# # Wide matmuls for the last 48 PEER up-projection keys, a vector-engine add of the two halves, new PSUM banks for late routing and a new bank order for the first down-projection key

A Trainium2 kernel in raw Bass, reviewed for correctness before it was run.

## The reference

~~~python
import jax, jax.numpy as jnp
from jax import lax
import numpy as np
D_MODEL = 1024
BATCH = 1
SEQ = 256
DEPTH = 1
N_MEM = 256
D_LRU = D_MODEL // 2
LRU_BLOCKS = 8
LRU_BLOCK_DIM = D_LRU // LRU_BLOCKS
CONV_WIDTH = 4
LRU_C = 8.0
D_ATTN = D_MODEL - D_LRU
ATTN_HEADS = 8
ATTN_HEAD_DIM = D_ATTN // ATTN_HEADS
MOBA_BLOCK = 256
MOBA_TOPK = 3
MOBA_Q_CHUNK = 16
D_IN = 2 * D_LRU + 3 * D_ATTN
CROSS_HEADS = 4
CROSS_HEAD_DIM = D_MODEL // CROSS_HEADS
PEER_KEYS = 128
PEER_EXPERTS = PEER_KEYS * PEER_KEYS
PEER_HEADS = 8
PEER_TOPK = 16
PEER_QDIM = 256
PEER_HALF = PEER_QDIM // 2
PEER_TOKEN_CHUNK = 128
PEER_V_SCALE = 0.5
EPS = 1e-6
NEG = -1e30
kernel_name = "hymba_rglru_moba_peer_block"
def rmsnorm(x, g):
    xf = x.astype(jnp.float32)
    y = xf * lax.rsqrt(jnp.mean(xf * xf, axis=-1, keepdims=True) + EPS)
    return (y * g.astype(jnp.float32)).astype(x.dtype)
def causal_depthwise_conv(x, w, b):
    y = lax.conv_general_dilated(
        x, w[:, None, :], window_strides=(1,), padding=[(CONV_WIDTH - 1, 0)],
        dimension_numbers=('NWC', 'WIO', 'NWC'), feature_group_count=x.shape[-1])
    return y + b
def rg_lru(x, wa, ba, wx, bx, lam):
    B, S, C = x.shape
    xb = x.reshape(B, S, LRU_BLOCKS, LRU_BLOCK_DIM)
    gate_r = jax.nn.sigmoid(jnp.einsum('bsnd,nde->bsne', xb, wa).reshape(B, S, C) + ba)
    gate_i = jax.nn.sigmoid(jnp.einsum('bsnd,nde->bsne', xb, wx).reshape(B, S, C) + bx)
    log_a = (-LRU_C * gate_r.astype(jnp.float32)) * jax.nn.softplus(-lam.astype(jnp.float32))
    a = jnp.exp(log_a)
    b = jnp.sqrt(-jnp.expm1(2.0 * log_a)) * (gate_i * x).astype(jnp.float32)
    def combine(left, right):
        a1, b1 = left
        a2, b2 = right
        return a1 * a2, a2 * b1 + b2
    _, h = lax.associative_scan(combine, (a, b), axis=1)
    return h.astype(x.dtype)
def moba_attention(q, k, v):
    B, S, H, Dh = q.shape
    nb = -(-S // MOBA_BLOCK)
    s_pad = nb * MOBA_BLOCK
    pad = [(0, 0), (0, s_pad - S), (0, 0), (0, 0)]
    q, k, v = (jnp.pad(t, pad).transpose(0, 2, 1, 3) for t in (q, k, v))
    scale = Dh ** -0.5
    k_blocks = k.reshape(B, H, nb, MOBA_BLOCK, Dh)
    v_blocks = v.reshape(B, H, nb, MOBA_BLOCK, Dh)
    k_mean = jnp.mean(k_blocks.astype(jnp.float32), axis=3)
    q_block = jnp.arange(s_pad) // MOBA_BLOCK
    gate = jnp.einsum('bhsd,bhnd->bhsn', q.astype(jnp.float32), k_mean)
    fully_past = jnp.arange(nb)[None, :] < q_block[:, None]
    gate = jnp.where(fully_past, gate, NEG)
    topk = min(MOBA_TOPK, nb)
    _, sel = lax.top_k(gate, topk)
    sel_valid = sel < q_block[:, None]
    gather_blocks = jax.vmap(jax.vmap(lambda blocks, idx: blocks[idx]))
    n_chunks = s_pad // MOBA_Q_CHUNK
    def chunk(c):
        start = c * MOBA_Q_CHUNK
        q_c = lax.dynamic_slice_in_dim(q, start, MOBA_Q_CHUNK, axis=2)
        sel_c = lax.dynamic_slice_in_dim(sel, start, MOBA_Q_CHUNK, axis=2)
        valid_c = lax.dynamic_slice_in_dim(sel_valid, start, MOBA_Q_CHUNK, axis=2)
        flat_sel = sel_c.reshape(B, H, MOBA_Q_CHUNK * topk)
        k_sel = gather_blocks(k_blocks, flat_sel).reshape(B, H, MOBA_Q_CHUNK, topk * MOBA_BLOCK, Dh)
        v_sel = gather_blocks(v_blocks, flat_sel).reshape(B, H, MOBA_Q_CHUNK, topk * MOBA_BLOCK, Dh)
        j = start // MOBA_BLOCK
        k_own = lax.dynamic_index_in_dim(k_blocks, j, axis=2, keepdims=False)
        v_own = lax.dynamic_index_in_dim(v_blocks, j, axis=2, keepdims=False)
        s_past = jnp.einsum('bhqd,bhqkd->bhqk', q_c, k_sel).astype(jnp.float32) * scale
        s_past = jnp.where(jnp.repeat(valid_c, MOBA_BLOCK, axis=-1), s_past, NEG)
        s_own = jnp.einsum('bhqd,bhkd->bhqk', q_c, k_own).astype(jnp.float32) * scale
        q_pos = start + jnp.arange(MOBA_Q_CHUNK)
        k_pos = j * MOBA_BLOCK + jnp.arange(MOBA_BLOCK)
        s_own = jnp.where(k_pos[None, :] <= q_pos[:, None], s_own, NEG)
        p = jax.nn.softmax(jnp.concatenate([s_past, s_own], axis=-1), axis=-1).astype(v.dtype)
        p_past, p_own = p[..., :topk * MOBA_BLOCK], p[..., topk * MOBA_BLOCK:]
        return (jnp.einsum('bhqk,bhqkd->bhqd', p_past, v_sel)
                + jnp.einsum('bhqk,bhkd->bhqd', p_own, v_own))
    out = lax.map(chunk, jnp.arange(n_chunks))
    out = out.transpose(1, 0, 3, 2, 4).reshape(B, s_pad, H, Dh)
    return out[:, :S]
def memory_cross_attention(xn, memn, w_q, w_k, w_v, w_o):
    B, S, _ = xn.shape
    M = memn.shape[1]
    q = (xn @ w_q).reshape(B, S, CROSS_HEADS, CROSS_HEAD_DIM)
    k = (memn @ w_k).reshape(B, M, CROSS_HEADS, CROSS_HEAD_DIM)
    v = (memn @ w_v).reshape(B, M, CROSS_HEADS, CROSS_HEAD_DIM)
    s = jnp.einsum('bshd,bmhd->bhsm', q, k).astype(jnp.float32) * CROSS_HEAD_DIM ** -0.5
    p = jax.nn.softmax(s, axis=-1).astype(v.dtype)
    o = jnp.einsum('bhsm,bmhd->bshd', p, v).reshape(B, S, D_MODEL)
    return o @ w_o
def peer_ffn(xn, w_q, sub_keys, u, v):
    B, S, D = xn.shape
    T = B * S
    t = xn.reshape(T, D)
    q = (t @ w_q).reshape(T, PEER_HEADS, 2, PEER_HALF)
    s = jnp.einsum('thpd,hpnd->thpn', q, sub_keys).astype(jnp.float32)
    s_top, i_top = lax.top_k(s, PEER_TOPK)
    cand_s = (s_top[:, :, 0, :, None] + s_top[:, :, 1, None, :]).reshape(T, PEER_HEADS, PEER_TOPK * PEER_TOPK)
    cand_i = (i_top[:, :, 0, :, None] * PEER_KEYS + i_top[:, :, 1, None, :]).reshape(T, PEER_HEADS, PEER_TOPK * PEER_TOPK)
    best_s, pos = lax.top_k(cand_s, PEER_TOPK)
    ids = jnp.take_along_axis(cand_i, pos, axis=-1).reshape(T, PEER_HEADS * PEER_TOPK)
    gates = jax.nn.softmax(best_s, axis=-1).reshape(T, PEER_HEADS * PEER_TOPK)
    n_chunks = T // PEER_TOKEN_CHUNK
    def chunk(args):
        x_c, ids_c, g_c = args
        act = jax.nn.gelu(jnp.einsum('td,ted->te', x_c, u[ids_c]), approximate=False)
        return jnp.einsum('te,ted->td', g_c.astype(x_c.dtype) * act, v[ids_c])
    y = lax.map(chunk, (t.reshape(n_chunks, PEER_TOKEN_CHUNK, D),
                        ids.reshape(n_chunks, PEER_TOKEN_CHUNK, -1),
                        gates.reshape(n_chunks, PEER_TOKEN_CHUNK, -1)))
    return y.reshape(B, S, D)
def hybrid_layer(x, mem, ln_mix_g, w_in, conv_w, conv_b, lru_wa, lru_ba, lru_wx, lru_bx,
                 lru_lambda, gn_lru_g, gn_attn_g, w_out, ln_cross_g, ln_mem_g, w_cq, w_ck,
                 w_cv, w_co, ln_ffn_g, peer_wq, peer_subkeys, peer_u, peer_v):
    B, S, _ = x.shape
    h = rmsnorm(x, ln_mix_g)
    proj = h @ w_in
    lru_x, lru_gate, q, k, v = jnp.split(
        proj, [D_LRU, 2 * D_LRU, 2 * D_LRU + D_ATTN, 2 * D_LRU + 2 * D_ATTN], axis=-1)
    lru_x = causal_depthwise_conv(lru_x, conv_w, conv_b)
    y_lru = rg_lru(lru_x, lru_wa, lru_ba, lru_wx, lru_bx, lru_lambda) * jax.nn.gelu(lru_gate, approximate=False)
    shp = (B, S, ATTN_HEADS, ATTN_HEAD_DIM)
    y_attn = moba_attention(q.reshape(shp), k.reshape(shp), v.reshape(shp)).reshape(B, S, D_ATTN)
    mixed = jnp.concatenate([rmsnorm(y_lru, gn_lru_g), rmsnorm(y_attn, gn_attn_g)], axis=-1)
    x = x + mixed @ w_out
    x = x + memory_cross_attention(rmsnorm(x, ln_cross_g), rmsnorm(mem, ln_mem_g), w_cq, w_ck, w_cv, w_co)
    x = x + peer_ffn(rmsnorm(x, ln_ffn_g), peer_wq, peer_subkeys, peer_u, peer_v)
    return x
def setup_inputs(seed: int = 0) -> dict:
    key = jax.random.key(seed)
    ks = jax.random.split(key, 32)
    def normal(k, shape, scale):
        return jax.random.normal(k, shape, jnp.float32) * scale
    def gain(k, shape):
        return 1.0 + normal(k, shape, 0.02)
    L = DEPTH
    u_a = jax.random.uniform(ks[8], (L, D_LRU), jnp.float32, minval=0.9, maxval=0.999)
    p_a = u_a ** (1.0 / LRU_C)
    lru_lambda = jnp.log(p_a) - jnp.log1p(-p_a)
    return {
        "x": normal(ks[0], (BATCH, SEQ, D_MODEL), 1.0),
        "mem": normal(ks[1], (BATCH, N_MEM, D_MODEL), 1.0),
        "ln_mix_g": gain(ks[2], (L, D_MODEL)),
        "w_in": normal(ks[3], (L, D_MODEL, D_IN), D_MODEL ** -0.5),
        "conv_w": normal(ks[4], (L, CONV_WIDTH, D_LRU), CONV_WIDTH ** -0.5),
        "conv_b": normal(ks[5], (L, D_LRU), 0.01),
        "lru_wa": normal(ks[6], (L, LRU_BLOCKS, LRU_BLOCK_DIM, LRU_BLOCK_DIM), LRU_BLOCK_DIM ** -0.5),
        "lru_ba": normal(ks[7], (L, D_LRU), 0.01),
        "lru_wx": normal(ks[9], (L, LRU_BLOCKS, LRU_BLOCK_DIM, LRU_BLOCK_DIM), LRU_BLOCK_DIM ** -0.5),
        "lru_bx": normal(ks[10], (L, D_LRU), 0.01),
        "lru_lambda": lru_lambda,
        "gn_lru_g": gain(ks[11], (L, D_LRU)),
        "gn_attn_g": gain(ks[12], (L, D_ATTN)),
        "w_out": normal(ks[13], (L, D_MODEL, D_MODEL), D_MODEL ** -0.5),
        "ln_cross_g": gain(ks[14], (L, D_MODEL)),
        "ln_mem_g": gain(ks[15], (L, D_MODEL)),
        "w_cq": normal(ks[16], (L, D_MODEL, D_MODEL), D_MODEL ** -0.5),
        "w_ck": normal(ks[17], (L, D_MODEL, D_MODEL), D_MODEL ** -0.5),
        "w_cv": normal(ks[18], (L, D_MODEL, D_MODEL), D_MODEL ** -0.5),
        "w_co": normal(ks[19], (L, D_MODEL, D_MODEL), D_MODEL ** -0.5),
        "ln_ffn_g": gain(ks[20], (L, D_MODEL)),
        "peer_wq": normal(ks[21], (L, D_MODEL, PEER_HEADS * PEER_QDIM), D_MODEL ** -0.5),
        "peer_subkeys": normal(ks[22], (L, PEER_HEADS, 2, PEER_KEYS, PEER_HALF), PEER_HALF ** -0.5),
        "peer_u": normal(ks[23], (L, PEER_EXPERTS, D_MODEL), D_MODEL ** -0.5),
        "peer_v": normal(ks[24], (L, PEER_EXPERTS, D_MODEL), PEER_V_SCALE),
        "ln_final_g": gain(ks[25], (D_MODEL,)),
    }
def reference(x, mem, ln_mix_g, w_in, conv_w, conv_b, lru_wa, lru_ba, lru_wx, lru_bx,
              lru_lambda, gn_lru_g, gn_attn_g, w_out, ln_cross_g, ln_mem_g, w_cq, w_ck,
              w_cv, w_co, ln_ffn_g, peer_wq, peer_subkeys, peer_u, peer_v, ln_final_g):
    for l in range(DEPTH):
        x = hybrid_layer(x, mem, ln_mix_g[l], w_in[l], conv_w[l], conv_b[l], lru_wa[l], lru_ba[l],
                         lru_wx[l], lru_bx[l], lru_lambda[l], gn_lru_g[l], gn_attn_g[l], w_out[l],
                         ln_cross_g[l], ln_mem_g[l], w_cq[l], w_ck[l], w_cv[l], w_co[l],
                         ln_ffn_g[l], peer_wq[l], peer_subkeys[l], peer_u[l], peer_v[l])
    return rmsnorm(x, ln_final_g)
_drawn_inputs = setup_inputs
def setup_inputs(seed=0):
    import zlib
    import numpy as np
    out = dict(_drawn_inputs(seed))
    spreads = {}
    factors = {'lru_ba': 8.0,
     'lru_bx': 6.934,
     'gn_lru_g': 2.789,
     'ln_cross_g': 7.406,
     'ln_mem_g': 6.05,
     'ln_final_g': 7.841,
     'ln_ffn_g': 8.0}
    for name, (base, spread) in spreads.items():
        noise = np.random.default_rng([zlib.crc32(name.encode()), seed]).standard_normal(out[name].shape)
        drawn = base * np.exp(spread * noise) if base else spread * noise
        out[name] = __import__('jax').numpy.asarray(drawn.astype(out[name].dtype))
    for name, factor in factors.items():
        out[name] = (out[name] * factor).astype(out[name].dtype)
    return out
~~~

## The kernel before

This version passed the check below.

Parts that the change does not touch are left out, as marked.

~~~python
from contextlib import ExitStack
import concourse.bass as bass
from concourse import mybir
F32 = mybir.dt.float32
F32R = mybir.dt.float32r
U32 = mybir.dt.uint32
ALU = mybir.AluOpType
ACT = mybir.ActivationFunctionType
X = mybir.AxisListType.X
XY = mybir.AxisListType.XY
ds = bass.ds
P = 128
T, D = 256, 1024
TT, DC = T // P, D // P
LC = 4
HEADS, DH = 8, 64
CHEADS, CDH = 4, 256
PH, TOPK, KEYS = 8, 16, 128
CONV = 4
EPS = 1e-6
NEG = -1e30
LOWEST = -3.0e38
WCOL = 256
PAR = {}
# ... lines 25 to 29 left out
NPAR = _at
UNITS = ([("w_in", WCOL * i, "cols") for i in range(8)] + [("w_in", WCOL * i, "rows") for i in range(8, 10)]
# ... lines 32 to 36 left out
NU = len(UNITS)
WRAW = 4
POOL_LOW = (U_CQ, U_PQ)
ACT_SCALED = ((2, 1), (3, 0))
DVE_EVAC = set(range(U_OUT, U_CV3)) | set(range(U_CO, U_PQ))
GRP = 4
NS, NSA = 48, 32
NSB = NS - NSA
DT = T - NS
HT = 64
OT = P - HT - NS
NGRP = OT // GRP
WT = P + HT
NDA, NDB = NSA * PH * TOPK // P, NSB * PH * TOPK // P
NSD = NDA + NDB
ACTB = 8
DUMP = 8
XR2_KEY = KEYS - 16
FMA0, NVG = 12, 3
NZERO = 6
WBK = 2
NWB = KEYS // WBK
SETS = ((0, 0, 64, 8), (0, 64, 64, 8), (1, 0, 32, 4), (1, 32, 32, 4))
BATCHES = ((0, 0, 1), (0, 1, 3), (0, 3, 5), (0, 5, PH), (1, 0, 3), (1, 3, PH))
EARLY = 2
PARTS0 = 14
HALVES = 0
WEAVE = 92
ROUTE0 = 95
def build(nc, x, mem, par, wa, wx, w, keys_t, u_t, v, wmap, adump, sgate, sidx, xres, out):
    ctx = ExitStack()
    with ctx:
        base = 16512
        def at(name, off, shape, dt=F32):
            return nc.alloc_sbuf_tensor_at(name, [P] + shape, dt, offset=base + off)
        def sem(name):
            return ctx.enter_context(nc.semaphore(name))
        K = 1024
        act_s = at("act_s", 0, [KEYS, NS])
        act_w = at("act_w", 24 * K, [KEYS, DT])
        vg = at("vg", 0, [NVG, D])
        acc_s = at("acc_s", 12 * K, [2, D])
        fin = at("fin", 24 * K, [DC, T])
        ysq = at("ysq", 32 * K, [DC, T])
        xr = at("xr", 128 * K, [TT, D])
        xt = at("xt", 136 * K, [DC, 2, T], F32R)
        raw = at("raw", 152 * K, [2, 2, D])
        hl = at("hl", 168 * K, [2, 2, D], F32R)
# ... lines 85 to 149 left out
        qt, ktt = lru[:, 6], lru[:, 7]
        def flat(ap):
            return ap.rearrange("p a b -> p (a b)")
        bank = [ctx.enter_context(nc.psum_tensor(f"bank{i}", [P, 512], F32)) for i in range(4, 8)]
        acc = ctx.enter_context(nc.psum_tensor("acc", [P, 4, 512], F32))
        SS, RS = 0, 16
        ND = 32
        SP = 48
        QS = 96
        WARM = 104
        GS = 72
# ... lines 161 to 176 left out
            "s_scores", "s_att_max", "s_att_exp", "s_att_probs", "s_att_transposed", "s_att_probs_t", "s_att_pv", "s_att_out"))
        s_cl = sem("s_cross_low")
        s_ks, s_ke, s_rt, s_ge, s_gr = (sem(n) for n in (
            "s_key_scores", "s_key_rows", "s_routed", "s_gate_exp", "s_gates"))
        s_zero = sem("s_zeroed")
        s_sca = [sem(f"s_scattered{i}") for i in range(len(SETS))]
        s_kt, s_kte = sem("s_key_cols_mm"), sem("s_key_cols")
        s_oi, s_ojq, s_oja, s_gm, s_gw, s_fx = (sem(n) for n in (
            "s_onehot_i", "s_sq_distance", "s_onehot_j", "s_route_mm", "s_route_placed", "s_late_gelu_used"))
        s_wb = [sem(f"s_wmap{i}") for i in range(2)]
        s_wbp = [sem(f"s_wmap_first{i}") for i in range(2)]
        s_A = sem("s_weighed")
        s_raw = [sem(f"s_raw{i}") for i in range(4)]
        s_uh, s_ul, s_um, s_ua = (sem(n) for n in ("s_u_high", "s_u_low", "s_u_mm", "s_u_gelu"))
        s_ad, s_ws, s_fma, s_al = (sem(n) for n in ("s_act_dumped", "s_sparse_weights", "s_sparse_fma", "s_al_sums"))
        s_stg, s_sst, s_sbk, s_ix = (sem(n) for n in (
            "s_sparse_staged", "s_sparse_stored", "s_sparse_back", "s_sparse_index"))
        s_ag = [sem(f"s_act_gathered{i}") for i in range(-(-NSD // ACTB))]
        s_vg = [sem(f"s_v_rows{i}") for i in range(NVG)]
        s_ysp = sem("s_y_sparse")
        s_vh, s_vl, s_Wh, s_Wl, s_vm = (sem(n) for n in ("s_v_high", "s_v_low", "s_a_high", "s_a_low", "s_v_mm"))
        s_ya, s_fs, s_ss, s_fd, s_fin = (sem(n) for n in ("s_y_added", "s_fin_squares", "s_fin_sums", "s_fin_dev", "s_fin"))
        s_fg, s_frc, s_fb, s_outa = (sem(n) for n in ("s_fin_gain", "s_fin_reciprocal", "s_fin_broadcast", "s_out_act"))
        def pcol(name, c, n=1):
            o = PAR[name][0] + c
            return pars[:, o:o + n]
        def rows(ap):
            return ap.rearrange("(t p) d -> p t d", p=P)
        wd = {n: a.rearrange("(c p) n -> p c n", p=P) for n, a in w.items()}
        vd = v.rearrange("(i q j) d -> q i j d", i=KEYS, j=2)
        SCB, TRB, OUB = 0, 2, 3
# ... lines 208 to 212 left out
        def wevac(eng, u):
            if u in (U_CV3 - 1, U_PQ - 1):
                eng.wait_ge(s_res, TT if u < U_CQ else 2 * TT)
            elif u in DVE_EVAC:
                eng.wait_ge(s_wevd, sum(1 for k in DVE_EVAC - {U_CV3 - 1} if k <= u))
            else:
                eng.wait_ge(s_weva, sum(1 for k in range(u + 1) if k not in DVE_EVAC))
        def norm_count(n, t):
            return TT * n + t + 1 + (n > 1)
        def part_key(n):
            return -(-3 * (n - PARTS0 + 1) // 2) - 1
        def set_ranks(ap, k):
            o = PH * sum(nr for _, _, _, nr in SETS[:k])
            return ap[:, o:o + PH * SETS[k][3]].rearrange("p (h r) -> p h r", h=PH)
        def batch_key(b):
            t, h0, h1 = BATCHES[b]
            return part_key(4 * (PH * t + h1) - 1)
        def eslot(k, part, second):
            return (hl[:, 0], hl[:, 1], hl2, hl3v if second else hl3u)[k][:, part]
        wz = wmap.rearrange("(p a n) o -> p a (n o)", p=P, n=512)
        wm = wmap.rearrange("(i j t) o -> i j (t o)", i=KEYS, t=WT)
        def ubank(j):
            return bank[j % 4] if j < WEAVE else bank[j % 2]
        def group_token(g):
            return HT + OT - GRP * (g + 1)
        def wslots(p):
            return (whl if p % 4 < 2 else whl2)[:, 2 * (p % 2):2 * (p % 2) + 2]
        def fma_step(c):
            return FMA0 + c * (KEYS - 4 - FMA0) // NSD
        fin_dev, fin_rec = stat[:, 106:106 + TT], stat[:, 108:108 + TT]
        def vbank(c):
            return acc[:, c] if c < 4 else bank[c - 4]
        SPARSE = ((P - NS, NSA, 0, NDA), (P - NSB, NSB, NDA, NDB))
        def placed(j):
            return GRP * max(0, min(NGRP, (j - ROUTE0) // 2 + 1))
        block = ctx.enter_context(nc.Block())
        @block.sync
        def _(sp):
# ... lines 251 to 282 left out
            def dump(j0, j1):
                sp.wait_ge(s_ua, j1)
                sp.dma_start(ad[:, j0:j1], act_s[:, j0:j1]).then_inc(s_ad, 16)
            for j in range(4, KEYS):
                sp.wait_ge(s_ul, j - 3)
# ... lines 288 to 317 left out
            for j in range(4, KEYS):
# ... lines 319 to 322 left out
                if j == XR2_KEY:
                    sp.wait_ge(s_um, KEYS)
                    sp.dma_start(xr2[:], rows(xres)).then_inc(s_xr2, 16)
                if j % 2 and (j + 3) // 2 < NWB:
# ... lines 327 to 333 left out
        def _(pool):
            nc.gpsimd.memset(bd[:].rearrange("p a b c -> p (a b c)"), 0.0).then_inc(s_const, 1)
            nc.gpsimd.memset(zeros[:], 0.0).then_inc(s_const, 1)
            nc.gpsimd.memset(ident[:], 0.0).then_inc(s_pool, 1)
            nc.gpsimd.memset(mask[:], 0.0).then_inc(s_pool, 1)
            pool.wait_ge(s_pool, 2)
# ... lines 340 to 345 left out
            nc.gpsimd.iota(iota[:], pattern=[[1, P]], base=0, channel_multiplier=0,
                           allow_small_or_imprecise_dtypes=True).then_inc(s_const, 1)
            nc.gpsimd.memset(ones[:], 1.0).then_inc(s_const, 1)
            for t in range(TT):
                nc.gpsimd.iota(tcol[:, t:t + 1], pattern=[[1, 1]], base=P * t, channel_multiplier=1,
                               allow_small_or_imprecise_dtypes=True).then_inc(s_const, 1)
            nc.gpsimd.memset(tcol[:, 3:4], EPS).then_inc(s_const, 1)
            nc.gpsimd.memset(cx[:, :, 0:CONV - 1], 0.0).then_inc(s_const, 1)
            def add(dst, src):
                return nc.gpsimd.tensor_tensor(dst, dst, src, ALU.add)
            pool.wait_ge(s_gss, 1)
            add(r_[:, 0], r_[:, 1]).then_inc(s_gad, 1)
            add(r_[:, 2], r_[:, 3]).then_inc(s_gad, 1)
            pool.wait_ge(s_gad, 2)
            add(r_[:, 0], r_[:, 2]).then_inc(s_gad, 1)
            for c in range(1, LC):
                pool.wait_ge(s_gss, 1 + c + 1)
                pool.wait_ge(s_gad, 2 + c)
                add(i_[:, 0], i_[:, c]).then_inc(s_gad, 1)
            for u in POOL_LOW:
                pool.wait_ge(s_wh, u + 1)
# ... lines 367 to 369 left out
            for b, (t, h0, h1) in enumerate(BATCHES):
                pool.wait_ge(s_gr, b + 1)
                for h in range(h0, h1):
                    for k in (2 * t, 2 * t + 1):
# ... lines 374 to 376 left out
                        for r in range(nr):
                            nc.gpsimd.indirect_dma_start(
                                out=wmap, out_offset=bass.IndirectOffsetOnAxis(ap=set_ranks(widx, k)[:, h, r:r + 1], axis=0),
                                in_=set_ranks(gate, k)[:, h, r:r + 1], in_offset=None, compute_op=ALU.add).then_inc(s_sca[k], 16)
            for k, (_, _, _, nr) in enumerate(SETS):
                pool.wait_ge(s_sca[k], 16 * nr * PH)
# ... lines 383 to 400 left out
        def _(act):
            def w_high(u):
                act.wait_ge(s_wr[u % WRAW], 16 * (u // WRAW + 1))
                if u >= 2:
                    act.wait_ge(s_wmm, u - 1)
                nc.scalar.activation(wsp[:, u % 2, 0], wraw[:, u % WRAW], ACT.Copy).then_inc(s_wh, 1)
            def unit(u):
                if u + 2 < NU:
# ... lines 409 to 426 left out
            def split0(c0, c1):
                return nc.scalar.activation(wsp[:, 0, 0, c0:c1], wraw[:, 0, c0:c1], ACT.Copy)
            def t_high(k, gain, dst, c0=0, c1=DC):
                for c in range(c0, c1):
                    if c % 2 == 0:
# ... lines 432 to 434 left out
            def unit_dst(u):
                def cols(dst, u0):
                    return lambda k: dst[:, 2 * (u - u0) + k]
                def token_rows(dst, u0):
                    return lambda k: dst[:, k, WCOL * (u - u0):WCOL * (u - u0) + WCOL]
                if u < U_GATE:
# ... lines 441 to 491 left out
            act.wait_ge(s_weva, 4)
            nc.scalar.activation(gel[:], gel[:], ACT.Gelu).then_inc(s_at, 1)
            act.wait_ge(s_b2, 1)
            nc.scalar.activation(th_[:], th_[:], ACT.Sqrt, scale=-1.0).then_inc(s_sqr, 1)
            def group_high(c):
                src, gain = (a_, "gn_lru") if c < LC else (ya, "gn_attn")
                nc.scalar.activation(mixt[:, c, 0], src[:, c % LC], ACT.Copy, scale=pcol(gain, c % LC)).then_inc(s_gh, 1)
            def softmax_exp(n, scale, widths, src):
                slot = n % 2
# ... lines 501 to 508 left out
            def probs_t(n, cols):
                slot = n % 2
                act.wait_ge(s_pt, n + 1)
                if n >= 2:
                    act.wait_ge(s_pv, n - 1)
                nc.scalar.activation(ptr[:, slot, 0:cols], bank[TRB][:, 0:cols], ACT.Copy).then_inc(s_pe, 1)
            def head_group(c):
                act.wait_ge(s_pve, 2 * c + 2)
# ... lines 517 to 558 left out
            def after_norm(u, k, gain):
# ... lines 560 to 562 left out
                t_high(k, gain, xt)
                nc.scalar.activation(wsp[:, u % 2, 0, 4:8], wraw[:, (u + 2) % WRAW, 4:8], ACT.Copy).then_inc(s_wh, 1)
            residual_units(U_OUT, 2)
            after_norm(U_CV3, 2, "ln_cross")
# ... lines 567 to 570 left out
            def cross_out(h):
                act.wait_ge(s_pv, HEADS + h + 1)
                nc.scalar.activation(oct_[:, 2 * h:2 * h + 2, 0], bank[OUB][:].rearrange("p (c t) -> p c t", c=2),
                                     ACT.Copy).then_inc(s_gh, 1)
            unit(U_CQ)
            unit(U_CQ + 1)
# ... lines 577 to 595 left out
            def key_rows(h):
                act.wait_ge(s_ks, h + 1)
                nc.scalar.activation(sr[:, :, h], bank[h % 4][:].rearrange("p (t n) -> p t n", t=TT), ACT.Copy).then_inc(s_ke, 1)
            def gate_exp(b):
                t, h0, h1 = BATCHES[b]
                act.wait_ge(s_rt, PH * t + h1)
                ex = krow[:, t, 2, TOPK * h0:TOPK * h1]
                nc.scalar.activation(ex, ex, ACT.Exp).then_inc(s_ge, 1)
            def split_high(k, landed, free, ready, second=False):
                if landed is not None:
                    act.wait_ge(s_raw[k], landed)
                if free is not None:
                    act.wait_ge(*free)
                nc.scalar.activation(eslot(k, 0, second), raw[:, k // 2, k % 2], ACT.Copy).then_inc(ready, 1)
            def gelu(j):
                act.wait_ge(s_um, j + 1)
                n = placed(j)
                nc.scalar.activation(act_w[:, j, 0:DT - n], ubank(j)[:, 0:DT - n], ACT.Gelu)
                if n:
                    if j >= ROUTE0 + 2:
                        act.wait_ge(s_fx, j - ROUTE0 - 1)
                    nc.scalar.activation(late[:, j % 2, 0:n], ubank(j)[:, DT - n:DT], ACT.Gelu)
                nc.scalar.activation(act_s[:, j], ubank(j)[:, DT:T], ACT.Gelu).then_inc(s_ua, 1)
            def onehots_j(g):
                t0, slot = group_token(g) - HT, g % 2
                if g >= 2:
                    act.wait_ge(s_gm, g - 1)
                for k in range(GRP):
                    last = nc.scalar.activation(oh_j[:, slot, k], iota[:], ACT.Square, scale=-1.0,
                                                bias=kt3[:, 1, t0 + k:t0 + k + 1])
                last.then_inc(s_ojq, 1)
                act.wait_ge(s_ojq, g + 1)
                nc.scalar.activation(oh_j[:, slot], oh_j[:, slot], ACT.Relu, scale=-1.0, bias=ones[:, 0:1]).then_inc(s_oja, 1)
            for u in range(U_PQ, NU):
                take_out(u)
                if u + 2 < NU:
                    w_high(u + 2)
                if u == U_PQ + 2:
                    gate_exp(0)
                if u == U_PQ + 6:
                    act.wait_ge(s_pv, HEADS + CHEADS)
                    split_high(0, 16, None, s_uh)
                if u < NU - 1:
                    key_rows(u - U_PQ)
            split_high(1, 16, None, s_uh)
            split_high(2, 16, (s_xd, 16), s_uh)
            gate_exp(1)
            key_rows(PH - 1)
            split_high(3, 16, None, s_uh)
            act.wait_ge(s_zero, 16 * NZERO)
            def a_high(p):
                act.wait_ge(s_A, p + 1)
                nc.scalar.activation(wslots(p)[:, :, 0], act_w[:, 2 * p:2 * p + 2], ACT.Copy).then_inc(s_Wh, 1)
            exps = EARLY
            for j in range(KEYS):
                gelu(j)
                landed = 16 * ((j + 4) // 4 + 1)
                if j < KEYS - 4:
                    split_high(j % 4, landed, (s_um, j + 1), s_uh)
                elif j < KEYS - 1:
                    split_high(j % 4, landed, (s_um, j + 1), s_vh, second=True)
                if exps < len(BATCHES) and j == batch_key(exps) + 2:
                    gate_exp(exps)
                    exps += 1
                if j == WEAVE:
                    act.wait_ge(s_kt, 1)
                    nc.scalar.activation(kt3[:], bank[2][:, 0:3 * P].rearrange("p (a t) -> p a t", a=3)[:, :, HT:HT + OT], ACT.Copy).then_inc(s_kte, 1)
                    act.wait_ge(s_kte, 1)
                if j + 2 in range(ROUTE0, ROUTE0 + 2 * NGRP, 2):
                    onehots_j((j + 2 - ROUTE0) // 2)
                if j == KEYS - 3:
                    act.wait_ge(s_gw, NGRP)
                    for p in range(2):
                        a_high(p)
            split_high(3, 16 * (KEYS // 4 + 1), (s_um, KEYS), s_vh, second=True)
            for p in (2, 3):
                a_high(p)
            act.wait_ge(s_fx, KEYS - ROUTE0)
            for j in range(KEYS - 4):
                split_high(j % 4, 16 * (KEYS // 4 + (j + 4) // 4 + 1), (s_vm, j + 1), s_vh, second=True)
                if j % 2 and (j + 7) // 2 < NWB:
                    a_high((j + 7) // 2)
            warm_sqrt()
            act.wait_ge(s_Wl, NWB)
            for c in range(DC):
                act.wait_ge(s_al, c + 1)
                nc.scalar.activation(fin[:, c], vbank(c)[:, DT:T + DT], ACT.Copy).then_inc(s_ysp, 1)
            for c in range(DC):
                act.wait_ge(s_ya, c + 1)
                nc.scalar.activation(ysq[:, c], fin[:, c], ACT.Square).then_inc(s_fs, 1)
                nc.scalar.activation(fin[:, c], fin[:, c], ACT.Copy, scale=pcol("ln_final", c)).then_inc(s_fg, 1)
            act.wait_ge(s_ss, 1)
            nc.scalar.activation(fin_dev, acc[:, 0, 0:TT], ACT.Sqrt, bias=tcol[:, 3:4], scale=1.0 / D).then_inc(s_fd, 1)
            for c in range(1, DC, 2):
                act.wait_ge(s_fin, c + 1)
                act.dma_start(out[P * c:P * c + P, :], fin[:, c]).then_inc(s_outa, 16)
        @block.vector
        def _(dve):
            V = nc.vector
# ... lines 695 to 702 left out
            def unit(u):
                if u + 2 < NU:
                    w_low(u + 2)
            def tile_norm(n, t, src, dst):
                dve.wait_ge(s_sq, TT * n + t + 1 if n < 2 else 2 * TT + 5 * (n - 2) + 3 + t + 1)
                ss = stat[:, SS + 2 * n + t:SS + 2 * n + t + 1]
                if n >= 2:
                    link(V.tensor_reduce(ss, stat[:, QS + 4 * t:QS + 4 * t + 4], X, ALU.add))
                V.tensor_scalar(ss, ss, 1.0 / D, EPS, ALU.mult, ALU.add).then_inc(s_var, 1)
                dve.wait_ge(s_std, norm_count(n, t))
                rd = stat[:, RS + 2 * n + t:RS + 2 * n + t + 1]
                if (n, t) in ACT_SCALED:
                    V.reciprocal(rd, rd).then_inc(s_rcp, 1)
                else:
                    link(V.reciprocal(rd, rd))
                    V.tensor_scalar(dst[:, t], src[:, t], rd, None, ALU.mult).then_inc(s_xs, 1)
            def t_low(k, gain, dst, c0=0, c1=DC):
                for c in range(c0, c1):
                    dve.wait_ge(s_th, DC * k + c + 2 - c % 2)
                    V.scalar_tensor_tensor(dst[:, c, 1], bank[c // 2][:, T * (c % 2):T * (c % 2) + T], pcol(gain, c),
                                           dst[:, c, 0].bitcast(F32), ALU.mult, ALU.subtract).then_inc(s_tl, 1)
            V.memset(stat[:, WARM:WARM + 1], 1.0).then_inc(s_warm, 1)
            for t in range(TT):
# ... lines 726 to 743 left out
            for s in range(1, CONV):
                dve.wait_ge(s_cv, LC * s)
                for mch in range(LC):
                    V.scalar_tensor_tensor(cv_[:, mch], cx[:, mch, s:s + T], pcol("conv_w", LC * s + mch), cv_[:, mch],
                                           ALU.mult, ALU.add).then_inc(s_cv, 1)
            t_low(1, "ln_mem", memt)
            unit(2)
# ... lines 751 to 780 left out
            link(V.tensor_tensor(r_[:], a_[:], a_[:], ALU.mult))
            V.scalar_tensor_tensor(th_[:], r_[:], 1.0, th_[:], ALU.add, ALU.mult).then_inc(s_b2, 1)
            unit(7)
            def normalise(n, widths):
# ... lines 785 to 794 left out
            def masked_max(h):
# ... lines 796 to 802 left out
                V.tensor_reduce(stat[:, ND + 6 * slot + 1:ND + 6 * slot + 2], pbuf[:, slot, P:3 * P], X, ALU.max,
                                negate=True).then_inc(s_mx, 1)
            def head_out(h):
                half = slice(64 * (h % 2), 64 * (h % 2) + 64)
# ... lines 807 to 844 left out
            dve.wait_ge(s_gmm, 1)
            V.tensor_scalar(stat[:, SS + 12:SS + 16], bank[OUB][:, T:T + 4], 1.0 / 512, EPS, ALU.mult, ALU.add).then_inc(s_var, 1)
            dve.wait_ge(s_std, 5)
            rs = stat[:, RS + 12:RS + 16]
# ... lines 849 to 904 left out
            unit(U_PQ - 1)
            def split_low(k, ready, have, second=False):
                dve.wait_ge(*have)
                V.tensor_tensor(eslot(k, 1, second), raw[:, k // 2, k % 2], eslot(k, 0, second).bitcast(F32),
# ... lines 909 to 922 left out
            def route_part(n, part):
# ... lines 924 to 933 left out
                else:
# ... lines 935 to 941 left out
                    link(V.tensor_reduce(krow[:, t, 0:2, ks], eq[:], X, ALU.add))
                    V.tensor_scalar(krow[:, t, 2, ks], topv[:, 2], topv[:, 2, 0:1], None, ALU.subtract).then_inc(s_rt, 1)
            def gates(b):
                t, h0, h1 = BATCHES[b]
# ... lines 946 to 959 left out
                if last_batch:
                    V.tensor_copy(stage_g[:], krow[:, t, 2]).then_inc(s_stg, 1)
                for k in (2 * t, 2 * t + 1):
                    _, t0, nt, nr = SETS[k]
# ... lines 964 to 966 left out
                        last = V.tensor_copy(set_ranks(widx, k)[p, h0:h1], to[src, :, rs])
                last.then_inc(s_gr, 1)
            def onehots_i(g):
                t0, slot = group_token(g) - HT, g % 2
                if g >= 2:
                    dve.wait_ge(s_gm, g - 1)
                for k in range(GRP):
                    c = t0 + k
                    last = V.tensor_scalar(oh_i[:, slot, k], iota[:], kt3[:, 0, c:c + 1], kt3[:, 2, c:c + 1],
                                           ALU.is_equal, ALU.mult)
                last.then_inc(s_oi, 1)
            def place(g):
                dve.wait_ge(s_gm, g + 1)
                j0, c = ROUTE0 + 2 * g, P + group_token(g)
                dve.wait_ge(s_ua, j0)
                w = bank[2 + g % 2][:].rearrange("p (t j) -> p j t", t=GRP)
                aw = act_w[:, :, c:c + GRP]
                V.tensor_copy(aw[:, j0:KEYS], w[:, j0:KEYS])
                V.tensor_tensor(aw[:, 0:j0], w[:, 0:j0], aw[:, 0:j0], ALU.mult).then_inc(s_gw, 1)
            def late_gelu(j):
                n = placed(j)
                dve.wait_ge(s_gw, n // GRP)
                dve.wait_ge(s_ua, j + 1)
                V.tensor_tensor(act_w[:, j, DT - n:DT], act_w[:, j, DT - n:DT], late[:, j % 2, 0:n], ALU.mult).then_inc(s_fx, 1)
            def route_parts(p0, p1):
                for p in range(p0, p1):
                    route_part(p // 4, p % 4)
            for u in range(U_PQ, NU - 2):
                unit(u)
                if u == U_PQ + 2:
                    gates(0)
# ... lines 998 to 1011 left out
            def a_low(p):
                dve.wait_ge(s_Wh, p + 1)
                V.tensor_tensor(wslots(p)[:, :, 1], act_w[:, 2 * p:2 * p + 2], wslots(p)[:, :, 0].bitcast(F32), ALU.subtract).then_inc(s_Wl, 1)
            def weigh(p):
                if p < 2:
                    dve.wait_ge(s_wbp[p], 16)
                else:
                    dve.wait_ge(s_wb[p % 2], 16 * (p // 2))
                aw = act_w[:, 2 * p:2 * p + 2, 0:WT]
                V.tensor_tensor(aw, aw, wblk[:, p % 2], ALU.mult).then_inc(s_A, 1)
            def sparse_fma(c):
                if c % ACTB == 0:
                    cs = slice(c, min(c + ACTB, NSD))
                    dve.wait_ge(s_ag[c // ACTB], 16 * (cs.stop - cs.start))
                    V.tensor_tensor(w_s[:, cs], gate_s[:, cs], aw_s[:, cs], ALU.mult).then_inc(s_ws, 1)
                    dve.wait_ge(s_ws, c // ACTB + 1)
                dve.wait_ge(s_vg[c % NVG], 16 * (c // NVG + 1))
                w, to = w_s[:, c:c + 1], acc_s[:, c // NDA]
                if c % NDA:
                    dve.wait_ge(s_fma, c)
                    V.scalar_tensor_tensor(to, vg[:, c % NVG], w, to, ALU.mult, ALU.add).then_inc(s_fma, 1)
                else:
                    V.tensor_scalar(to, vg[:, c % NVG], w, None, ALU.mult).then_inc(s_fma, 1)
            parts, batches = PARTS0, EARLY
            for j in range(KEYS):
                if HALVES <= j < KEYS - 4:
                    split_low_halves(j % 4, s_ul, (s_uh, j + 5))
                elif j < KEYS - 4:
                    split_low(j % 4, s_ul, (s_uh, j + 5))
                elif j < KEYS - 1:
                    split_low(j % 4, s_vl, (s_vh, j + 5 - KEYS), second=True)
                if batches < len(BATCHES) and j == batch_key(batches) + 4:
                    gates(batches)
                    batches += 1
                if parts < 4 * TT * PH and j == part_key(parts):
                    route_part(parts // 4, parts % 4)
                    parts += 1
                if j in range(ROUTE0, ROUTE0 + 2 * NGRP, 2):
                    place((j - ROUTE0) // 2)
                if placed(j):
                    late_gelu(j)
                if j == ROUTE0 - 2:
                    dve.wait_ge(s_kte, 1)
                if j == ROUTE0 + 2 * NGRP:
                    dve.wait_ge(s_sbk, 64)
# ... lines 1057 to 1083 left out
            for c in range(DC):
                dve.wait_ge(s_ysp, c + 1)
                dve.wait_ge(s_yc, c + 1)
                V.tensor_tensor(fin[:, c, NS:T], vbank(c)[:, 0:DT], fin[:, c, NS:T], ALU.add).then_inc(s_ya, 1)
            dve.wait_ge(s_fd, 1)
            V.reciprocal(fin_rec, fin_dev).then_inc(s_frc, 1)
            dve.wait_ge(s_fb, 1)
            dve.wait_ge(s_fg, DC)
            for c in range(DC):
                V.tensor_tensor(fin[:, c], fin[:, c], acc[:, 1, 0:T], ALU.mult).then_inc(s_fin, 1)
        @block.tensor
        def _(pe):
# ... lines 1096 to 1135 left out
            def scores(h):
# ... lines 1137 to 1140 left out
                pe.matmul(b[:, 0:P], qt[half, h // 2, 0:P], ktt[half, h // 2, 0:P], start=True, stop=True)
                pe.matmul(b[:, P:3 * P], qt[half, h // 2, P:2 * P], ktt[half, h // 2, :], start=True, stop=True).then_inc(s_sc, 1)
            def probs_t(h):
                pe.wait_ge(s_pn, h + 1)
# ... lines 1145 to 1148 left out
                pe.transpose(bank[TRB][:, P:2 * P], p[:, P:2 * P], ident[:])
                pe.transpose(bank[TRB][:, 2 * P:3 * P], p[:, 2 * P:3 * P], ident[:]).then_inc(s_pt, 1)
            def head_pv(h):
                half = slice(64 * (h % 2), 64 * (h % 2) + 64)
# ... lines 1153 to 1156 left out
                pe.matmul(bank[OUB][half, 0:T], v_sb[:, 0, vh], ptr[:, h % 2, 0:T], start=True, stop=False)
                pe.matmul(bank[OUB][half, P:T], v_sb[:, 1, vh], ptr[:, h % 2, T:T + P], start=False, stop=True).then_inc(s_pv, 1)
            def keep_busy(n, dst, src):
                for _ in range(n):
                    pe.matmul(dst[:, 0:P], src, src, start=True, stop=True, skip_group_check=True)
# ... lines 1162 to 1175 left out
            for mch in range(LC):
                pe.matmul(bank[mch][:, 0:T], bd[:, 0, mch], cv_[:, mch], start=True, stop=True)
                pe.matmul(bank[mch][:, T:2 * T], bd[:, 1, mch], cv_[:, mch], start=True, stop=True).then_inc(s_lg, 1)
            for u in range(4, 9):
                unit(u, xt)
# ... lines 1181 to 1284 left out
            for u in range(U_PQ + 1, NU):
                unit(u, xt, part=(0, LC))
                key_scores(u - U_PQ - 1)
                unit(u, xt, part=(LC, DC))
            def u_key(slot, dst):
                uh = eslot(slot, 0, False).rearrange("p (c i) -> p c i", c=DC)
                ul = eslot(slot, 1, False).rearrange("p (c i) -> p c i", c=DC)
                for c in range(DC):
                    pe.matmul(dst, uh[:, c], xt[:, c, 0], start=(c == 0), stop=False)
                    pe.matmul(dst, uh[:, c], xt[:, c, 1], start=False, stop=False)
                    last = pe.matmul(dst, ul[:, c], xt[:, c, 0], start=False, stop=(c == DC - 1))
                last.then_inc(s_um, 1)
            for k in range(4):
                pe.wait_ge(s_ul, k + 1)
                pe.wait_ge(s_ke, 5 + k)
                u_key(k, ubank(k)[:, 0:T])
                if k == 0:
                    key_scores(PH - 1)
            with pe.Fori(1, WEAVE // 4) as it:
                for k in range(4):
                    pe.wait_ge(s_ul, it * 4 + (k + 1))
                    pe.wait_ge(s_ua, it * 4 + (k - 3))
                    u_key(k, bank[k][:, 0:T])
            def route(g):
                slot = g % 2
                pe.wait_ge(s_oi, g + 1)
                pe.wait_ge(s_oja, g + 1)
                if g >= 2:
                    pe.wait_ge(s_gw, g - 1)
                for k in range(GRP):
                    last = pe.matmul(bank[2 + slot][:, P * k:P * k + P], oh_i[:, slot, k], oh_j[:, slot, k], start=True, stop=True)
                last.then_inc(s_gm, 1)
            for j in range(WEAVE, KEYS):
                pe.wait_ge(s_ul, j + 1)
                pe.wait_ge(s_ua, j - 3 if j < WEAVE + 2 else j - 1)
                u_key(j % 4, ubank(j)[:, 0:T])
                if j == WEAVE:
                    pe.wait_ge(s_gr, len(BATCHES))
                    pe.wait_ge(s_ua, WEAVE)
                    for k in range(3):
                        last = pe.transpose(bank[2][:, P * k:P * k + P], krow[:, 1, k], ident[:])
                    last.then_inc(s_kt, 1)
                if j in range(ROUTE0, ROUTE0 + 2 * NGRP, 2):
                    route((j - ROUTE0) // 2)
            def v_key(k, first=False, final=False, ahead=None):
                vh, vl = eslot(k % 4, 0, True), eslot(k % 4, 1, True)
                whole = (whl if k % 8 < 4 else whl2)[:, k % 4]
                for c in range(DC):
                    if first and c == 4:
                        pe.wait_ge(s_ua, KEYS)
                        pe.wait_ge(s_gw, NGRP)
                    if ahead:
                        ahead(c)
                    q = slice(P * c, P * c + P)
                    both = vbank(c).rearrange("p (a t) -> p a t", a=2)[:, :, 0:DT]
                    pe.matmul(both, vh[:, q], whole, start=first, stop=False, skip_group_check=True)
                    last = pe.matmul(both[:, 0], vl[:, q], whole[:, 0], start=False, stop=False, skip_group_check=True)
                    if final:
                        last.then_inc(s_al, 1)
                return last
            def v_chunk(k, c):
                vh, vl = eslot(k % 4, 0, True), eslot(k % 4, 1, True)
                ah, al = whl2[:, k % 4, 0], whl2[:, k % 4, 1]
                q = slice(P * c, P * c + P)
                for a, b in ((ah, vh), (al, vh), (ah, vl)):
                    last = pe.matmul(vbank(c)[:, 0:DT], b[:, q], a, start=False, stop=False, skip_group_check=True)
                return last
            def square_sum(c):
# ... lines 1353 to 1365 left out
            for j in range(8):
                pe.wait_ge(s_vl, j + 1)
                pe.wait_ge(s_Wl, j // 2 + 1)
                v_key(j, first=j == 0).then_inc(s_vm, 1)
            with pe.Fori(1, KEYS // 8 - 1) as it:
                for k in range(8):
                    pe.wait_ge(s_vl, it * 8 + (k + 1))
                    pe.wait_ge(s_Wl, it * 4 + (k // 2 + 1))
                    v_key(k).then_inc(s_vm, 1)
            for j in range(KEYS - 8, KEYS - 2):
# ... lines 1376 to 1402 left out
def kernel(**inputs):
# ... lines 1404 to 1422 left out
    ap = {k: nc.dram_tensor(k, a.shape, mybir.dt.from_np(a.dtype), kind="ExternalInput").ap() for k, a in arrays.items()}
    wmap = nc.dram_tensor("wmap", (KEYS * KEYS * WT, 1), F32, kind="Internal").ap()
    adump = nc.dram_tensor("adump", (KEYS * KEYS * NS, 1), F32, kind="Internal").ap()
    sgate = nc.dram_tensor("sgate", (P * NSD, 1), F32, kind="Internal").ap()
    sidx = nc.dram_tensor("sidx", (P * NSD, 1), U32, kind="Internal").ap()
    xres = nc.dram_tensor("xres", (T, D), F32, kind="Internal").ap()
    out = nc.dram_tensor("out", (D, T), F32, kind="ExternalOutput").ap()
# ... lines 1430 to 1434 left out
~~~

## The change

From key 80 on, each up-projection key runs one 512-column matmul per chunk over the high and low parts of the activations side by side, plus one 256-column matmul for the low weights. This replaces three 256-column matmuls. The vector engine adds the two halves into one of two `acc` banks and Gelu reads from there, so all four `bank` tensors keep rotating. Late routing moves to the other two `acc` banks, and the first down-projection key visits its banks in the order in which they come free.

~~~diff
--- before.py
+++ after.py
@@ -61,8 +61,9 @@
 EARLY = 2
 PARTS0 = 14
 HALVES = 0
 WEAVE = 92
+WIDE0 = 80
 ROUTE0 = 95
 def build(nc, x, mem, par, wa, wx, w, keys_t, u_t, v, wmap, adump, sgate, sidx, xres, out):
     ctx = ExitStack()
     with ctx:
@@ -188,8 +189,9 @@
         s_A = sem("s_weighed")
         s_raw = [sem(f"s_raw{i}") for i in range(4)]
         s_uh, s_ul, s_um, s_ua = (sem(n) for n in ("s_u_high", "s_u_low", "s_u_mm", "s_u_gelu"))
         s_ad, s_ws, s_fma, s_al = (sem(n) for n in ("s_act_dumped", "s_sparse_weights", "s_sparse_fma", "s_al_sums"))
+        s_us = sem("s_u_halves_added")
         s_stg, s_sst, s_sbk, s_ix = (sem(n) for n in (
             "s_sparse_staged", "s_sparse_stored", "s_sparse_back", "s_sparse_index"))
         s_ag = [sem(f"s_act_gathered{i}") for i in range(-(-NSD // ACTB))]
         s_vg = [sem(f"s_v_rows{i}") for i in range(NVG)]
@@ -231,9 +233,9 @@
             return (hl[:, 0], hl[:, 1], hl2, hl3v if second else hl3u)[k][:, part]
         wz = wmap.rearrange("(p a n) o -> p a (n o)", p=P, n=512)
         wm = wmap.rearrange("(i j t) o -> i j (t o)", i=KEYS, t=WT)
         def ubank(j):
-            return bank[j % 4] if j < WEAVE else bank[j % 2]
+            return bank[j % 4]
         def group_token(g):
             return HT + OT - GRP * (g + 1)
         def wslots(p):
             return (whl if p % 4 < 2 else whl2)[:, 2 * (p % 2):2 * (p % 2) + 2]
@@ -607,16 +609,21 @@
                 if free is not None:
                     act.wait_ge(*free)
                 nc.scalar.activation(eslot(k, 0, second), raw[:, k // 2, k % 2], ACT.Copy).then_inc(ready, 1)
             def gelu(j):
-                act.wait_ge(s_um, j + 1)
+                if j < WIDE0:
+                    act.wait_ge(s_um, j + 1)
+                    u = ubank(j)
+                else:
+                    act.wait_ge(s_us, j - WIDE0 + 1)
+                    u = acc[:, j % 2]
                 n = placed(j)
-                nc.scalar.activation(act_w[:, j, 0:DT - n], ubank(j)[:, 0:DT - n], ACT.Gelu)
+                nc.scalar.activation(act_w[:, j, 0:DT - n], u[:, 0:DT - n], ACT.Gelu)
                 if n:
                     if j >= ROUTE0 + 2:
                         act.wait_ge(s_fx, j - ROUTE0 - 1)
-                    nc.scalar.activation(late[:, j % 2, 0:n], ubank(j)[:, DT - n:DT], ACT.Gelu)
-                nc.scalar.activation(act_s[:, j], ubank(j)[:, DT:T], ACT.Gelu).then_inc(s_ua, 1)
+                    nc.scalar.activation(late[:, j % 2, 0:n], u[:, DT - n:DT], ACT.Gelu)
+                nc.scalar.activation(act_s[:, j], u[:, DT:T], ACT.Gelu).then_inc(s_ua, 1)
             def onehots_j(g):
                 t0, slot = group_token(g) - HT, g % 2
                 if g >= 2:
                     act.wait_ge(s_gm, g - 1)
@@ -647,20 +654,23 @@
                 act.wait_ge(s_A, p + 1)
                 nc.scalar.activation(wslots(p)[:, :, 0], act_w[:, 2 * p:2 * p + 2], ACT.Copy).then_inc(s_Wh, 1)
             exps = EARLY
             for j in range(KEYS):
-                gelu(j)
                 landed = 16 * ((j + 4) // 4 + 1)
+                if j < WIDE0:
+                    gelu(j)
                 if j < KEYS - 4:
                     split_high(j % 4, landed, (s_um, j + 1), s_uh)
                 elif j < KEYS - 1:
                     split_high(j % 4, landed, (s_um, j + 1), s_vh, second=True)
+                if j >= WIDE0:
+                    gelu(j)
                 if exps < len(BATCHES) and j == batch_key(exps) + 2:
                     gate_exp(exps)
                     exps += 1
                 if j == WEAVE:
                     act.wait_ge(s_kt, 1)
-                    nc.scalar.activation(kt3[:], bank[2][:, 0:3 * P].rearrange("p (a t) -> p a t", a=3)[:, :, HT:HT + OT], ACT.Copy).then_inc(s_kte, 1)
+                    nc.scalar.activation(kt3[:], acc[:, 2, 0:3 * P].rearrange("p (a t) -> p a t", a=3)[:, :, HT:HT + OT], ACT.Copy).then_inc(s_kte, 1)
                     act.wait_ge(s_kte, 1)
                 if j + 2 in range(ROUTE0, ROUTE0 + 2 * NGRP, 2):
                     onehots_j((j + 2 - ROUTE0) // 2)
                 if j == KEYS - 3:
@@ -978,9 +988,9 @@
             def place(g):
                 dve.wait_ge(s_gm, g + 1)
                 j0, c = ROUTE0 + 2 * g, P + group_token(g)
                 dve.wait_ge(s_ua, j0)
-                w = bank[2 + g % 2][:].rearrange("p (t j) -> p j t", t=GRP)
+                w = acc[:, 2 + g % 2].rearrange("p (t j) -> p j t", t=GRP)
                 aw = act_w[:, :, c:c + GRP]
                 V.tensor_copy(aw[:, j0:KEYS], w[:, j0:KEYS])
                 V.tensor_tensor(aw[:, 0:j0], w[:, 0:j0], aw[:, 0:j0], ALU.mult).then_inc(s_gw, 1)
             def late_gelu(j):
@@ -1031,10 +1041,17 @@
                     dve.wait_ge(s_fma, c)
                     V.scalar_tensor_tensor(to, vg[:, c % NVG], w, to, ALU.mult, ALU.add).then_inc(s_fma, 1)
                 else:
                     V.tensor_scalar(to, vg[:, c % NVG], w, None, ALU.mult).then_inc(s_fma, 1)
+            def wide_sum(j):
+                dve.wait_ge(s_um, j + 1)
+                if j >= WIDE0 + 2:
+                    dve.wait_ge(s_ua, j - 1)
+                V.tensor_reduce(acc[:, j % 2, 0:T], ubank(j)[:].rearrange("p (a t) -> p t a", a=2), X, ALU.add).then_inc(s_us, 1)
             parts, batches = PARTS0, EARLY
             for j in range(KEYS):
+                if j >= WIDE0:
+                    wide_sum(j)
                 if HALVES <= j < KEYS - 4:
                     split_low_halves(j % 4, s_ul, (s_uh, j + 5))
                 elif j < KEYS - 4:
                     split_low(j % 4, s_ul, (s_uh, j + 5))
@@ -1299,9 +1316,9 @@
                 pe.wait_ge(s_ke, 5 + k)
                 u_key(k, ubank(k)[:, 0:T])
                 if k == 0:
                     key_scores(PH - 1)
-            with pe.Fori(1, WEAVE // 4) as it:
+            with pe.Fori(1, WIDE0 // 4) as it:
                 for k in range(4):
                     pe.wait_ge(s_ul, it * 4 + (k + 1))
                     pe.wait_ge(s_ua, it * 4 + (k - 3))
                     u_key(k, bank[k][:, 0:T])
@@ -1311,29 +1328,43 @@
                 pe.wait_ge(s_oja, g + 1)
                 if g >= 2:
                     pe.wait_ge(s_gw, g - 1)
                 for k in range(GRP):
-                    last = pe.matmul(bank[2 + slot][:, P * k:P * k + P], oh_i[:, slot, k], oh_j[:, slot, k], start=True, stop=True)
+                    last = pe.matmul(acc[:, 2 + slot, P * k:P * k + P], oh_i[:, slot, k], oh_j[:, slot, k], start=True, stop=True)
                 last.then_inc(s_gm, 1)
-            for j in range(WEAVE, KEYS):
+            def u_key_wide(slot, dst):
+                uh = eslot(slot, 0, False).rearrange("p (c i) -> p c i", c=DC)
+                ul = eslot(slot, 1, False).rearrange("p (c i) -> p c i", c=DC)
+                for c in range(DC):
+                    pe.matmul(dst, uh[:, c], flat(xt[:, c]), start=(c == 0), stop=False, skip_group_check=True)
+                    last = pe.matmul(dst[:, 0:T], ul[:, c], xt[:, c, 0], start=False, stop=(c == DC - 1), skip_group_check=True)
+                last.then_inc(s_um, 1)
+            for j in range(WIDE0, KEYS):
                 pe.wait_ge(s_ul, j + 1)
-                pe.wait_ge(s_ua, j - 3 if j < WEAVE + 2 else j - 1)
-                u_key(j % 4, ubank(j)[:, 0:T])
+                if j < WIDE0 + 4:
+                    pe.wait_ge(s_ua, j - 3)
+                else:
+                    pe.wait_ge(s_us, j - WIDE0 - 3)
+                u_key_wide(j % 4, ubank(j)[:])
                 if j == WEAVE:
                     pe.wait_ge(s_gr, len(BATCHES))
-                    pe.wait_ge(s_ua, WEAVE)
                     for k in range(3):
-                        last = pe.transpose(bank[2][:, P * k:P * k + P], krow[:, 1, k], ident[:])
+                        last = pe.transpose(acc[:, 2, P * k:P * k + P], krow[:, 1, k], ident[:])
                     last.then_inc(s_kt, 1)
                 if j in range(ROUTE0, ROUTE0 + 2 * NGRP, 2):
                     route((j - ROUTE0) // 2)
             def v_key(k, first=False, final=False, ahead=None):
                 vh, vl = eslot(k % 4, 0, True), eslot(k % 4, 1, True)
                 whole = (whl if k % 8 < 4 else whl2)[:, k % 4]
-                for c in range(DC):
-                    if first and c == 4:
+                for c in (2, 3, 4, 5, 6, 0, 7, 1) if first else range(DC):
+                    if first and c == 2:
+                        pe.wait_ge(s_gw, NGRP)
+                    if first and c == 0:
+                        pe.wait_ge(s_ua, KEYS - 1)
+                    if first and c >= 4:
+                        pe.wait_ge(s_us, KEYS - WIDE0 - 7 + c)
+                    if first and c == 1:
                         pe.wait_ge(s_ua, KEYS)
-                        pe.wait_ge(s_gw, NGRP)
                     if ahead:
                         ahead(c)
                     q = slice(P * c, P * c + P)
                     both = vbank(c).rearrange("p (a t) -> p a t", a=2)[:, :, 0:DT]
~~~

## The check

The check is the build for the chip, then a run in the instruction-level simulator with its race detector on. The run must end, and the outputs must be finite and agree with the reference within bounds. The ways it can end:

A. it passes
B. a data race: two accesses to the same memory (SBUF, PSUM or DRAM) that nothing orders, a PSUM bank conflict among them
C. a semaphore race: a wait that different increments can meet, or an increment or clear that is not ordered with a wait and can change what the wait sees
D. deadlock or hang: instructions wait on each other for ever, whether the build finds the cycle, the simulator stops, or the run times out
E. NaN or inf turns up in an output or on the way
F. wrong values: finite, but they differ from the reference by more than the check allows
G. a read of memory that was never written or still holds another tile's data, or an access out of bounds
H. the build refuses the kernel: no space, an operand or instruction that the hardware rules do not allow, or a check of the builder such as low-precision accumulation
I. the chip stops the program with an error

## The review, before the run

**Product and layout.** `flat(xt[:, c])` is `[P, 512]`, high part then low part. The first matmul has `start=(c == 0)` and covers the whole bank, so both halves are written before any read. `ul·xh` accumulates into `dst[:, 0:T]`. The sum of the halves is `uh·xh + ul·xh + uh·xl`, the same three terms as before. The width of 512 fp32 is exactly one bank, the limit the Trainium skill's PSUM page gives for one matmul. The second half never receives `stop=True`, but these matmuls use `skip_group_check`. The existing `v_key` results are also read after `stop=False`.

**`wide_sum` operands.** The view `"p (a t) -> p t a"` is reduced over X into `[P, 256]` fp32. There is one PSUM tensor input and a 4-byte PSUM output, both legal for VectorE by the same page.

**`bank[j % 4]`, PE against readers.**
- Keys 80–83 wait `s_ua >= j - 3`, which is Gelu of key j-4, the last narrow reader.
- From key 84 the wait is `s_us >= j - 83`. The sum of key j-4 is increment number j-4-80+1 = j-83, so the count is exact.
- `Fori(1, WIDE0 // 4)` covers keys 4–79, and the static loop starts at 80 with no gap.

**`acc[:, 0:2]`, DVE against ACT.**
- `wide_sum(j)` waits `s_ua >= j - 1`, meaning Gelu j-2 has finished with the same bank.
- Gelu j waits `s_us >= j - 79`, its own sum.
- Sums 80 and 81 have no such wait. Their `s_um` wait follows PE's `s_ua >= 77`, which follows every `take_out` on ACT.

**`acc[:, 2:4]`.**
- The transposes at key 92 write `acc[:, 2]` and `kt3` is read from it. `route(0)` waits `s_oja`, which ACT raises after its own `s_kte` wait.
- `route(g)` waits `s_gw >= g - 1` for g >= 2, so `place(g-2)` has released the slot.
- Dropping the `s_ua, WEAVE` wait is sound because Gelu no longer reads that bank. `krow` is still covered by `s_gr`.

**First `v_key`.**
- Banks 2 and 3 wait for all four placements.
- c = 4..7 wait `s_us` 45, 46, 47, 48, the sums of keys 124–127, which are the last users of `bank[0..3]`.
- c = 0 waits `s_ua` 127 (Gelu 126) and c = 1 waits 128 (Gelu 127). Each bank is visited once with `start=True`.

**Deadlock.** This is the riskiest area, because DVE and ACT now wait on each other every trip.
- DVE step j needs PE key j and Gelu j-2. ACT step j needs PE key j, then sum j. PE key j needs DVE step j-4. Every edge points backwards or to an earlier statement of the same trip.
- `late_gelu(j)` needs Gelu j, which needs sum j, and that sum heads the DVE trip.
- ACT splits before Gelu for j >= 80, so the `s_uh` wait in DVE trip j is met before ACT blocks on the sum.
- At key 103 DVE waits `s_sbk`, but sum 103 is already issued and Gelu 103 is not held.
- At ACT step 125 Gelu 125 precedes the `s_A` waits, so the `s_ua >= 126` wait of sum 127 does not depend on them.
- `gates(5)` runs at DVE step 78, well before PE's `s_gr` wait at 92.

**Least trusted place.** It is the sync queue's `dump`, whose call sites are not shown. Gelu j1-1 now follows the split of key j1+3 on ACT, so `s_ua >= j1` needs raw key j1+3 loaded, one key more than before. A dump issued with less than three keys of lead would hang. Raw slots turn over about eight keys ahead, so a dump that close is unlikely.

**Weaker transitive order.** `s_um = 128` used to imply `s_ua >= 126` and now implies 122. The visible users either run on ACT itself, or have explicit `s_ua` or `s_fx` waits, or come after the dumps in queue order.

**Semaphores.** `s_us` has a single incrementer, DVE, with 48 increments. Numerics stay fp32.

A 0.87, B 0.04, C 0.01, D 0.04, E 0.005, F 0.015, G 0.005, H 0.01, I 0.005.

Forecast: A

## The result

The version passed the check. It also gave the right result on a Trainium2 chip.

## An earlier try

An earlier version of this change failed with a data race:

~~~text
PsumBankConflict: PSUM bank conflict (core 0): PE WRITE(bank6) and the earlier DVE READ(bank6) both use PSUM bank 2, partitions 0-31, and nothing orders them: the earlier instruction is DVE instruction #1066 and engine PE is only synchronized with DVE instructions through #1064. Two engines may not access one 2048-byte PSUM bank within the same 32-partition quadrant at the same time, reads included and whether or not their bytes overlap (here partitions 0-127 on DVE and 0-127 on PE): the bank is one single-ported RAM per partition and the hardware does not arbitrate. On trn2 the NEFF runs to completion and NRT reports TRAINIUM_NC_ERROR_TYPE_PSUM_COLLISION (NRT_EXEC_COMPLETED_WITH_ERR, code 1004), a colliding read can return corrupted data and a colliding Activation or DVE write is mostly dropped; measured for every pairing of a PE write, an Activation read or write and a DVE read or write in one block, clean across quadrants and across banks. Order the two with a semaphore wait, or put them on different banks. (neuron-cc's scheduler fences such pairs, in a pass concourse does not run; Tile serializes the accesses to each PSUM bank.)
[cut]
~~~

From that version to this one:

~~~diff
--- before.py
+++ after.py
@@ -1354,20 +1354,20 @@
                     route((j - ROUTE0) // 2)
             def v_key(k, first=False, final=False, ahead=None):
                 vh, vl = eslot(k % 4, 0, True), eslot(k % 4, 1, True)
                 whole = (whl if k % 8 < 4 else whl2)[:, k % 4]
                 for c in (2, 3, 4, 5, 6, 0, 7, 1) if first else range(DC):
                     if first and c == 2:
                         pe.wait_ge(s_gw, NGRP)
                     if first and c == 0:
                         pe.wait_ge(s_ua, KEYS - 1)
-                    if first and c == 7:
-                        pe.wait_ge(s_us, KEYS - WIDE0)
+                    if first and c >= 4:
+                        pe.wait_ge(s_us, KEYS - WIDE0 - 7 + c)
                     if first and c == 1:
                         pe.wait_ge(s_ua, KEYS)
                     if ahead:
                         ahead(c)
                     q = slice(P * c, P * c + P)
                     both = vbank(c).rearrange("p (a t) -> p a t", a=2)[:, :, 0:DT]
                     pe.matmul(both, vh[:, q], whole, start=first, stop=False, skip_group_check=True)
                     last = pe.matmul(both[:, 0], vl[:, q], whole[:, 0], start=False, stop=False, skip_group_check=True)
                     if final:
~~~

## Which parts matter

Each of these was run through the same check:

- the change without its part at lines 982 to 1037 (from `w = bank[2 + g % 2][:].rearrange("p (t j) -> p j t", t=GRP)`) of the kernel before: deadlocked ("DeadlockException: Deadlock detected! / simulate(): machine quiescent with 51 timeline(s) still parked — deadlock: /   core 0 I-1561: parked on SemWait { wait: SyncWait { sync_type: semaphore, id: 191, ant_name: Some("s_act_dumped"), wait_mode: sem_ge_imm, wait_value: Some(256), wait_reg: None }, receive_overhead_ns: 8 }")
- the change without its part at lines 1303 to 1335 (from `with pe.Fori(1, WEAVE // 4) as it:`) of the kernel before: failed with a data race ("PsumBankConflict: PSUM bank conflict (core 0): PE WRITE(bank6) and the earlier DVE READ(bank6) both use PSUM bank 2, partitions 0-31, and nothing orders them: the earlier instruction is DVE instruction #915 and engine PE is only synchronized with DVE instructions through #914. Two engines may not access one 2048-byte PSUM bank within the same 32-partition quadrant at the same time, reads included and whether or not their bytes overlap (here partitions 0-127 on DVE and 0-127 on PE): the bank is one single-ported RAM per partition and the hardware does not")

## Why

The change puts a DVE step between PE and ACT for keys 80 to 127 and reassigns banks. The risk lies in when each bank becomes free.

**First down-projection key.** An earlier try and its fix decide this place.
- `v_key` with `first` visits `(2, 3, 4, 5, 6, 0, 7, 1)`, and for `c >= 4`, `vbank(c)` is `bank[c - 4]`. The last readers of `bank[0..3]` are the sums of keys 124 to 127, which are increments 45 to 48 of `s_us`.
- The line `pe.wait_ge(s_us, KEYS - WIDE0 - 7 + c)` gives 45, 46, 47 and 48 for c = 4, 5, 6 and 7.
- The earlier try waited only at `c == 7`, for 48. In its order, c = 4, 5 and 6 were written before that wait.
- The checker reported PE WRITE(bank6) against a DVE READ(bank6). The list starts at `bank4`, so `bank6` is `bank[2]`, which is c = 6 and was last read by the sum of key 126 (126 % 4 = 2).
- Moving to one wait per bank is the whole difference between that try and this version.
- By reading, not run: c = 4 and 5 may already have been ordered there. `s_Wl >= 1` needs `a_high(0)`, which ACT issues after Gelu 125, and Gelu 125 waits for sum 125. No wait shown before c = 6 is seen to reach sum 126, which agrees with the report.

**The `acc` banks in that key.**
- c = 0 waits `s_ua` 127, which is Gelu 126. c = 1 waits 128, which is Gelu 127.
- c = 2 waits `s_gw` at `NGRP` = 4, so all four placements have read `acc[:, 2:4]`.

**Rotation of the four `bank` tensors.** Key 84 waits `s_us >= 1`, the sum of key 80 in the same bank, and each later key waits one more. By reading, not run, the `s_ul >= j + 1` wait of key j may order the same sum, because DVE raises it in trip j-4 after `wide_sum(j - 4)`; no run shows that this `s_us` count is needed.

**The sum itself.**
- The run without the part that holds `wide_sum` and its call deadlocked. That part also moves `place` to `acc`.
- In code order, ACT reaches `gelu(80)` and waits `act.wait_ge(s_us, j - WIDE0 + 1)`. The holder is the `wide_sum` at the head of DVE trip 80, and with that part gone no shown line increments `s_us`.
- `s_ua` therefore stops at 80, and `dump` waits for it. The one waiter printed, on `s_act_dumped` for 256, is downstream of that.
- In the full version `wide_sum(j)` heads the trip. Placed after `late_gelu(j)`, which waits `s_ua >= j + 1`, it would wait on itself through Gelu j for a placed key (not run).

**Routing off `bank[2:4]`.**
- The run without the PE part kept `route` on `bank[2 + slot]` and the narrow products, while `ubank` already rotated over four banks. It raced, again PE against DVE on bank6.
- By reading, a likely place is `route(0)` after key 95. PE's latest `s_ua` wait there is 94, which reaches Gelu 93 and sum 93, and no other wait shown is seen to reach sum 94, which reads `bank[2]`. The message does not name the PE instruction.
- With routing in `acc[:, 2:4]` and Gelu in `acc[:, 0:2]`, the three uses no longer meet.

**Numbers.** The first wide matmul has `start=(c == 0)` and 512 columns, so both halves are fresh. The reduce adds `uh·xl` to `uh·xh + ul·xh`, the old three terms.

**Not settled.** No run removes on its own any of these: the `s_ua` waits at c = 0 and c = 1, the `s_ua` wait inside `wide_sum`, or the new order of split and Gelu on ACT. The deadlock run says nothing separately about the bank used in `place`.

## On a chip

This version also gave the right result on a Trainium2 chip, as the result states. The Trainium skill's PSUM page says the hardware does not arbitrate a bank conflict and that reads near the edge of the overlap can go wrong without an error, so the ordering claim rests on the race detector and the waits in the code more than on one clean chip run.

## The review in hindsight

The forecast was right. The deciding step was "c = 4..7 wait `s_us` 45, 46, 47, 48, the sums of keys 124–127", which ties each bank to its last reader; the earlier try raced exactly where a wait came too late for c = 6. The counts for `bank[j % 4]` and the backward-edge argument for the DVE and ACT loop also hold.

The ranking was weaker. The review called deadlock the riskiest area and the sync queue's `dump` the least trusted place, and treated the first `v_key` as routine. The earlier failure lay in that key, and the full version's run ended without a hang. The review also did not say why the visiting order matters there: a wait protects only the banks visited after it, so one wait for 48 at c = 7 comes too late for c = 4, 5 and 6.

The remark that ACT splits before Gelu is true but not needed against deadlock. With Gelu first, `wide_sum(j)` still heads the DVE trip and releases it before the `s_uh` wait (by reading, not run).

## What to carry to other kernels

When an engine is inserted between a PSUM producer and its old reader, recompute the last reader of every bank and check the next writer's wait against that reader, bank by bank. When a loop visits banks in a custom order, read the waits in that order, because a single larger wait does nothing for banks written before it. When one use of a bank set changes its rotation, recheck every other user of those banks, and move it or order it, in the same change: the run that kept the old PE code under the new rotation ended in a PSUM bank conflict.
